# A change to a kernel

A Trainium2 kernel in raw Bass for eight cores. Each change is traced through the code before it is run; then its result is given, and at the end why.

## The inputs

From the reference program:

~~~python
D_MODEL = 1024
BATCH = 1
SEQ = 16384
DEPTH = 1
HEAD_DIM = 64
ATTN_GROUPS = ((128, 1), (512, 4), (2048, 16))
HEADS_PER_GROUP = 4
N_ATTN_HEADS = HEADS_PER_GROUP * len(ATTN_GROUPS)
ATTN_WIDTH = N_ATTN_HEADS * HEAD_DIM
ATTN_OUT_WIDTH = HEADS_PER_GROUP * HEAD_DIM
POOL_WINDOWS = (2, 4, 8, 16)
POOL_GROUP_WIDTH = D_MODEL // 16
POOL_WIDTH = POOL_GROUP_WIDTH * len(POOL_WINDOWS)
N_BRANCHES = 2
IN_WIDTH = 3 * ATTN_WIDTH + POOL_WIDTH + N_BRANCHES * D_MODEL
FFN_HIDDEN = -(-8 * D_MODEL // (3 * 256)) * 256
ROPE_THETA = 10000.0
EPS = 1e-6
NEG_INF = -1e30
kernel_name = "hybrid_dilated_attn_pool_gated_swiglu"
def setup_inputs(seed: int = 0) -> dict:
    key = jax.random.key(seed)
    ks = jax.random.split(key, 13)
    f32 = jnp.float32
    def w(k, shape, fan_in):
        return jax.random.normal(k, shape, f32) * (fan_in ** -0.5)
    def gain(k, n):
        return 1.0 + 0.1 * jax.random.normal(k, (DEPTH, n), f32)
    return {
        "x": jax.random.normal(ks[0], (BATCH, SEQ, D_MODEL), f32),
        "g_pre_mix": gain(ks[1], D_MODEL),
        "w_in": w(ks[2], (DEPTH, D_MODEL, IN_WIDTH), D_MODEL),
        "w_pool_mix": w(ks[3], (DEPTH, len(POOL_WINDOWS), POOL_GROUP_WIDTH, POOL_GROUP_WIDTH), POOL_GROUP_WIDTH),
        "pool_scale": gain(ks[4], POOL_WIDTH),
        "w_proj_attn": w(ks[5], (DEPTH, ATTN_OUT_WIDTH, D_MODEL), ATTN_OUT_WIDTH),
        "w_proj_pool": w(ks[6], (DEPTH, POOL_WIDTH, D_MODEL), POOL_WIDTH),
        "w_out": w(ks[7], (DEPTH, D_MODEL, D_MODEL), D_MODEL),
        "g_post_mix": gain(ks[8], D_MODEL),
        "g_pre_ffn": gain(ks[9], D_MODEL),
        "w_gate_up": w(ks[10], (DEPTH, D_MODEL, 2 * FFN_HIDDEN), D_MODEL),
        "w_down": w(ks[11], (DEPTH, FFN_HIDDEN, D_MODEL), FFN_HIDDEN),
        "g_post_ffn": gain(ks[12], D_MODEL),
    }
~~~

## The kernel

This version passes the check below. Parts that the changes do not touch are left out, as marked.

~~~python
import numpy as np
import concourse.bass as bass
import concourse.mybir as mybir
from concourse.bass_utils import run_bass_kernel_spmd
F32 = mybir.dt.float32
BF16 = mybir.dt.bfloat16
AF = mybir.ActivationFunctionType
ALU = mybir.AluOpType
NCORES = 8
S = 16384
D = 1024
T = S // NCORES
NT = T // 128
HT = 2048
FF = 2816
NJ = FF // 128
EPS = 1e-6
KB = 1024
# ... lines 19 to 32 left out
    def wait(self, *evs):
        for ev in evs:
            if ev is None:
                continue
            if isinstance(ev, (list, tuple)):
                self.wait(*ev)
                continue
            key = id(ev.sem)
            if self.seen.get(key, 0) >= ev.val:
                continue
            self.seen[key] = ev.val
            sem, val = ev.sem, ev.val
            self.meta.append(("wait", id(sem), val))
            self.ops.append(lambda e, sem=sem, val=val: e.wait_ge(sem, val))
    def op(self, fn, waits=(), signal=True):
        self.wait(*waits)
        if signal:
            self.count += 1
            sem, val = self.sem, self.count
            self.meta.append(("inc", id(sem), 1))
            self.ops.append(lambda e, fn=fn, sem=sem: fn(e).then_inc(sem, 1))
            return Ev(sem, val)
        self.ops.append(lambda e, fn=fn: fn(e))
        return None
    def last(self):
        return Ev(self.sem, self.count) if self.count else None
    def dma(self, out, in_, dsem, waits=(), **kw):
        self.wait(*waits)
        dsem.count += 16
        sem = dsem.sem
        self.meta.append(("inc", id(sem), 16))
        self.ops.append(lambda e, out=out, in_=in_, sem=sem, kw=kw: e.dma_start(out=out, in_=in_, **kw).then_inc(sem, 16))
        return Ev(sem, dsem.count)
# ... lines 66 to 69 left out
class Prog:
# ... lines 71 to 76 left out
        self.sp = Eng("sync")
# ... lines 78 to 88 left out
    def dsem(self, name):
        return DSem(self.new_sem(name))
    def sb(self, name, shape, dtype, off):
        esz = 2 if dtype == BF16 else 4
        n = 1
        for s_ in shape[1:]:
            n *= s_
        assert off % 32 == 0, (name, off)
        assert off + n * esz <= ARENA_BYTES, (name, off, n * esz)
        self.nsb += 1
        return self.nc.alloc_sbuf_tensor_at("%s_%d" % (name, self.nsb), list(shape), dtype, offset=ARENA_BASE + off)
    def barrier(self):
        evs = [e.last() for e in self.cengs]
        for e in self.engs:
            e.wait(*evs)
    def check_deadlock(self):
# ... lines 105 to 107 left out
        while progress:
            progress = False
            for e in self.engs:
                while pos[e.name] < len(e.meta):
                    kind, sid, val = e.meta[pos[e.name]]
                    if kind == "wait":
                        if semv.get(sid, 0) >= val:
# ... lines 115 to 118 left out
                    else:
                        semv[sid] = semv.get(sid, 0) + val
# ... lines 121 to 125 left out
    def run(self):
        self.check_deadlock()
        nc = self.nc
        with nc.Block() as block:
            @block.tensor
            def _(e):
# ... lines 132 to 134 left out
            def _(e):
# ... lines 136 to 138 left out
            def _(e):
# ... lines 140 to 142 left out
            def _(e):
# ... lines 144 to 146 left out
            def _(e):
# ... lines 148 to 153 left out
class Ring:
    def __init__(self, items):
        self.items = list(items)
        self.free = [None] * len(self.items)
        self.i = 0
    def get(self):
        k = self.i % len(self.items)
        self.i += 1
        return k, self.items[k], self.free[k]
    def release(self, k, ev):
        self.free[k] = ev
def build_program(taps=(), stop_after=None):
    nc = bass.Bass("TRN2", target_bir_lowering=False)
    def din(name, shape, dt=F32):
        return nc.dram_tensor(name, list(shape), dt, kind="ExternalInput").ap()
    xh = din("xh", [HT, D])
    xo = din("xo", [T, D])
    wq_d = din("wq", [6, 128, 8, 128])
    wk_d = din("wk", [6, 128, 8, 128])
    wv_d = din("wv", [3, 128, 8, 256])
    wu_d = din("wu", [2, 128, 8, 128])
    wg_d = din("wg", [8, 128, 2, 8, 128])
    wmix_d = din("wmix", [4, 64, 64])
# ... lines 177 to 188 left out
    cos_d = din("cost", [128, HT + T])
    sin_d = din("sint", [128, HT + T])
    ident_d = din("ident", [128, 128])
    rotm_d = din("rotm", [128, 128])
    masks_d = din("masks", [128, 3, 512])
# ... lines 194 to 198 left out
    P = Prog(nc)
    pe, act, dve, pool, sp = P.pe, P.act, P.dve, P.pool, P.sp
    d_tap = P.dsem("d_tap")
    def tap(name, ap):
        if name not in tap_d:
            return
        P.barrier()
        nd = len(tap_d[name].shape)
        idx = tuple(slice(None) for _ in range(nd))
        evt = sp.dma(tap_d[name][idx], ap, d_tap)
        for e_ in P.engs:
            e_.wait(evt)
    def finish():
        P.barrier()
# ... lines 213 to 215 left out
    pscm = nc.psum_tensor("ps", [128, 8, 512], F32)
    ps = pscm.__enter__()
    bank_free = [None] * 8
# ... lines 219 to 224 left out
    ident = P.sb("ident", [128, 128], BF16, take(256))
    rotm = P.sb("rotm", [128, 128], BF16, take(256))
    masks = P.sb("masks", [128, 3, 512], BF16, take(3072))
    gpre = P.sb("gpre", [128, 8], F32, take(32))
    gffn = P.sb("gffn", [128, 8], F32, take(32))
    pscale = P.sb("pscale", [128, 2], F32, take(8))
    invw = P.sb("invw", [128, 2], F32, take(8))
    invc = P.sb("invc", [128, 2, 16], F32, take(128))
    uh = P.sb("uh", [128, 2, 16], F32, take(128))
    ssA = P.sb("ssA", [128, 48], F32, take(192))
    msA = P.sb("msA", [128, 48], F32, take(192))
    rsA = P.sb("rsA", [128, 48], F32, take(192))
    nhalf = P.sb("nhalf", [128, 1], F32, take(64))
    onesb = P.sb("onesb", [128, 64], BF16, take(128))
    wmixb = P.sb("wmixb", [128, 2, 128], BF16, take(512))
    assert o <= 6 * KB + 512, o
    o = 7 * KB
    R_HT = take(32 * KB)
    R_K = take(35328)
    R_Q = take(24 * KB)
    R_V = take(36480)
    R_W = take(24 * KB)
    R_WS = take(8 * KB)
    R_ST = take(17 * KB)
    R_ZT = take(8 * KB)
    R_YP = take(8 * KB)
    R_PT = take(4 * KB)
    R_END = o
    assert o + 2 * KB <= ARENA_BYTES, o
    hT = P.sb("hT", [128, 8, 2048], BF16, R_HT)
    kT = [P.sb("kT0", [128, 2, 2176], BF16, R_K),
          P.sb("kT1", [128, 2, 2560], BF16, R_K + 8704),
          P.sb("kT2", [128, 2, 4096], BF16, R_K + 8704 + 10240)]
    KOFF = [1920, 1536, 0]
    qT = P.sb("qT", [128, 6, 2048], BF16, R_Q)
    R_X = R_V + 8 * KB
    v_part = [(0, 16, P.sb("vA0", [128, 16, 4, 64], BF16, R_V)), (16, 48, P.sb("vA1", [128, 32, 4, 64], BF16, R_X)),
              (48, 69, P.sb("vA2", [128, 21, 4, 64], BF16, R_X + 16512))]
    def v_blk(blk):
        for lo, hi, t in v_part:
            if lo <= blk < hi:
                return t[:, blk - lo, :, :]
    d_c = P.dsem("d_const")
    act.dma(gpre[:, :], gpre_d[:, :], d_c)
    act.dma(gffn[:, :], gffn_d[:, :], d_c)
    act.dma(pscale[:, :], pscale_d[:, :], d_c)
    act.dma(invw[:, :], invw_d[:, :], d_c)
    ev_const = act.dma(invc[:, :, :], invc_d[:, :, :], d_c)
    ev_ms1 = dve.op(lambda e: e.memset(nhalf[:, :], -0.5))
    ev_ms3 = dve.op(lambda e: e.memset(onesb[:, :], 1.0))
    ev_ms4 = dve.op(lambda e: e.memset(wmixb[:, :, :], 0.0))
    pool.wait(ev_ms1)
    dve.wait(ev_const)
# ... lines 278 to 321 stand in the diff
        if rstd_mode["act"]:
            e1 = act.op(lambda e: e.activation(out=msA[:, col:col + 1], in_=ssA[:, col:col + 1], func=AF.Sqrt, scale=1.0 / D, bias=EPS), waits=[ev_ss])
            return dve.op(lambda e: e.reciprocal(out=rsA[:, col:col + 1], in_=msA[:, col:col + 1]), waits=[e1])
        e1 = pool.op(lambda e: e.tensor_scalar(out=msA[:, col:col + 1], in0=ssA[:, col:col + 1], scalar1=1.0 / D, scalar2=EPS,
# ... lines 326 to 336 stand in the diff
        jl = junks if jl is None else jl
        st = junk_st if st is None else st
        k = st["i"] % 2
        st["i"] += 1
        ev = act.op(lambda e: e.activation(out=jl[k][:, :], in_=in_ap, func=AF.Square, accum_out=ssA[:, col:col + 1]),
# ... lines 342 to 410 stand in the diff
        pe.wait(fr, bank_free[bank], *extra_waits)
        ev = None
        for k in range(8):
            ev = pe.op(lambda e, k=k: e.matmul(ps[:, bank, 0:n], lhsT=wfn(k), rhs=rhsfn(k), start=(k == 0), stop=(k == 7)),
# ... lines 415 to 502 stand in the diff
        for k in range(8):
# ... lines 504 to 511 stand in the diff
        pj_ring.release(k_, ev2)
        bank_free[bank] = ev2
        return ev2
    def blk_idx(g, s_, m):
        if g == 0:
            return 48 if m == 0 else m - 1
# ... lines 518 to 611 stand in the diff
        if c == 0:
            return eng.op(lambda e: e.tensor_tensor(out=Z[64:128, 3:L], in0=Y[64:128, 3:L], in1=Y[64:128, 1:L - 2], op=ALU.add), waits=[e1])
        e2 = eng.op(lambda e: e.tensor_tensor(out=Z[:, 3:L], in0=Y[:, 3:L], in1=Y[:, 1:L - 2], op=ALU.add), waits=[e1])
        e3 = eng.op(lambda e: e.tensor_tensor(out=Y[:, 7:L], in0=Z[:, 7:L], in1=Z[:, 3:L - 4], op=ALU.add), waits=[e2])
# ... lines 616 to 632 stand in the diff
        elif g == 1:
            cols = slice(512 * (m - 1) + s_, 512 * m, 4)
        else:
            cols = slice(s_, 2048, 16)
        v_block(wvr, g, lambda k: hT[:, k, cols], blk_idx(g, s_, m), evac=evac)
    for n in range(16):
        v_own(0, 0, 1 + n)
# ... lines 640 to 646 stand in the diff
        bank_free[bank] = ev2
    acc = P.sb("acc", [128, 2, 2, 2048], F32, R_W)
    PT = [P.sb("PT%d" % i, [128, 2, 512], BF16, off) for i, off in enumerate((R_YP, R_YP + 2 * KB, R_END))]
    pt_free = [None, None, None]
# ... lines 651 to 657 stand in the diff
            kb = 4 * s_ + slot + m
            return slice(kb * 128, (kb + 1) * 128), blk_idx(0, 0, kb)
        if g == 1:
            return slice(s_ * 640 + 128 * (slot + m), s_ * 640 + 128 * (slot + m + 1)), blk_idx(1, s_, slot + m)
        r = 4 * s_ + slot
        return slice(r * 256 + 128 * m, r * 256 + 128 * (m + 1)), blk_idx(2, r, m)
    def att_scores(u):
        g, s_, half, pr = units[u]
        ks, (b0, b1), frS = s_ring.get()
        pe.wait(frS, bank_free[b0], bank_free[b1])
        for sl in range(2):
            slot = 2 * half + sl
            qs = slice((4 * s_ + slot) * 128, (4 * s_ + slot + 1) * 128)
            for prev in range(2):
                kc, _ = kcol(g, s_, slot, prev)
                col = slice((2 * prev + sl) * 128, (2 * prev + sl + 1) * 128)
                for hf in range(2):
                    ev = pe.op(lambda e, hf=hf, bank=(b0, b1)[hf], qs=qs, kc=kc, col=col: e.matmul(
                        ps[:, bank, col], lhsT=kT[g][64 * hf:64 * hf + 64, pr, kc], rhs=qT[64 * hf:64 * hf + 64, 2 * g + pr, qs], start=True, stop=True),
                        signal=(sl == 1 and prev == 1 and hf == 1))
        k3 = u % 3
        ev_e = act.op(lambda e: e.activation(out=PT[k3][:, :, :], in_=ps[:, b0:b0 + 2, :], func=AF.Exp, scale=0.125), waits=[ev, pt_free[k3]])
        s_ring.release(ks, ev_e)
        bank_free[b0] = ev_e
        bank_free[b1] = ev_e
        mv = 2 if g == 2 else (1 if half == 0 and (g == 1 or s_ == 0) else 0)
        att_ev[u] = dve.op(lambda e: e.tensor_tensor(out=PT[k3][:, :, :], in0=PT[k3][:, :, :], in1=masks[:, mv, :].unsqueeze(1).to_broadcast([128, 2, 512]),
                                                     op=ALU.mult), waits=[ev_e])
    def att_apply(u):
        g, s_, half, pr = units[u]
        k3 = u % 3
        ko, bank, frO = o_ring.get()
        pe.wait(frO, bank_free[bank], att_ev[u])
        for sl in range(2):
            for prev in (1, 0):
                _, blk = kcol(g, s_, 2 * half + sl, prev)
                col = slice((2 * prev + sl) * 128, (2 * prev + sl + 1) * 128)
# ... lines 695 to 698 left out
        for prev in (1, 0):
# ... lines 700 to 704 left out
        src = ps[:, bank, :].rearrange("p (n t) -> p n t", n=2)
        if g == 0:
            t0 = s_ * 512 + half * 256
            dst = acc[:, :, pr, t0:t0 + 256]
        elif g == 1:
            dst = acc[:, :, pr, s_ + 1024 * half:1024 * (half + 1):4]
        else:
            src = ps[:, bank, :].rearrange("p (n r a) -> p n r a", n=2, r=2)
            r0 = 4 * s_ + 2 * half
            dst = acc[:, :, pr, :].rearrange("p n (a r) -> p n r a", r=16)[:, :, r0:r0 + 2, :]
        if g == 0:
            ev2 = act.op(lambda e: e.activation(out=dst, in_=src, func=AF.Copy), waits=[ev, ev_z[0]])
            acc0[0] = ev2
        else:
            ev2 = dve.op(lambda e: e.tensor_tensor(out=dst, in0=src, in1=dst, op=ALU.add), waits=[ev, acc0[0]])
        o_ring.release(ko, ev2)
        bank_free[bank] = ev2
    units = [(g, s_, half, pr) for g in range(3) for s_ in range(4) for half in range(2) for pr in range(2)]
    att_ev = {}
    acc0 = [None]
    fill = {}
    for n in range(16):
        fill.setdefault(9 + n // 2, []).append(lambda n=n: v_own(1, n // 4, 1 + n % 4))
        fill.setdefault(17 + n * 3 // 4, []).append(lambda n=n: v_own(2, n, 1))
    for c in range(2):
        for b in range(4):
            fill.setdefault(2 + 4 * c + b if c == 0 else 8 + b // 2, []).insert(0, lambda c=c, b=b: pool_mix(c, b))
# ... lines 732 to 740 stand in the diff
            att_apply(u - 2)
        if u == 32:
            ev_v = pe.last()
    ev_attn = dve.last()
    tap("hT", hT[:, :, :])
    tap("qT", qT[:, :, :])
    tap("acc", acc[:, :, :, :])
    tap("ypool", ypool[:, :, :])
    if stop_after == "attn":
        return finish()
    wpa = P.sb("wpa", [128, 2, D], BF16, R_YP + 4 * KB)
    wpp = P.sb("wpp", [128, 2, D], BF16, R_PT)
    oT2 = P.sb("oT2", [128, 2, 2048], BF16, R_Q + 16 * KB)
    wgs = [P.sb("wgs0", [128, 2, 8, 128], BF16, R_ST + 8 * KB), P.sb("wgs1", [128, 2, 8, 128], BF16, R_V + 16 * KB)]
    d_wm2 = P.dsem("d_wm2")
    pool.dma(wpa[:, :, :], wpa_d[:, :, :], d_wm2, waits=[ev_v])
    ev_wp = pool.dma(wpp[:, :, :], wpp_d[:, :, :], d_wm2)
    d_wg = [P.dsem("d_wg%d" % i) for i in range(2)]
    ev_wg_next = pool.dma(wgs[0][:, :, :, :], wg_d[0], d_wg[0], waits=[ev_z[1]])
    for b in range(4):
        tok = slice(b * 512, (b + 1) * 512)
        ev_ln = act.op(lambda e, tok=tok: e.activation(out=acc[:, 1, :, tok], in_=acc[:, 1, :, tok], func=AF.Ln), waits=[ev_attn])
        ev_ex = act.op(lambda e, tok=tok: e.activation(out=acc[:, 1, :, tok], in_=acc[:, 1, :, tok], func=AF.Exp, scale=-1.0), waits=[ev_ln])
        dve.op(lambda e, tok=tok: e.tensor_tensor(out=oT2[:, :, tok], in0=acc[:, 0, :, tok], in1=acc[:, 1, :, tok], op=ALU.mult), waits=[ev_ex])
    P.barrier()
# ... lines 766 to 775 left out
    d_wo = P.dsem("d_wo")
# ... lines 777 to 780 left out
    for c in range(8):
        wb = c % 2
        ev_wg = ev_wg_next
        if c + 1 < 8:
            ev_wg_next = pool.dma(wgs[(c + 1) % 2][:, :, :, :], wg_d[c + 1], d_wg[(c + 1) % 2], waits=[wg_free[(c + 1) % 2]])
        if c == 1:
            for k in range(8):
                ev_wo = pool.dma(wout[:, k, :], wout_d[:, k, :], d_wo)
            ev_gp = sp.dma(gpost[:, :], gpost_d[:, :], P.dsem("d_gpost"))
        for b in range(4):
            ub = mu % 2
# ... lines 792 to 794 left out
            pe.wait(frm, bank_free[b1], bank_free[b2], bank_free[b3], bank_free[b4], ev_wg, ev_wp)
# ... lines 796 to 809 left out
            ea = act.op(lambda e, ub=ub, b1=b1: e.activation(out=sga[ub][:, :], in_=ps[:, b1, :], func=AF.Sigmoid), waits=[e1, sg_free[ub]])
            eb = act.op(lambda e, ub=ub, b2=b2: e.activation(out=sgp[ub][:, :], in_=ps[:, b2, :], func=AF.Sigmoid), waits=[e2])
            em1 = dve.op(lambda e, ub=ub, b3=b3: e.tensor_tensor(out=m1[ub][:, :], in0=ps[:, b3, :], in1=sga[ub][:, :], op=ALU.mult), waits=[ea, e3, m_free[ub]])
            em2 = dve.op(lambda e, ub=ub, b4=b4: e.tensor_tensor(out=m2[ub][:, :], in0=ps[:, b4, :], in1=sgp[ub][:, :], op=ALU.mult), waits=[eb, e4])
# ... lines 814 to 817 left out
            eo = pool.op(lambda e, ub=ub, c=c, tok=tok: e.tensor_tensor(out=mT[:, c, tok], in0=m1[ub][:, :], in1=m2[ub][:, :], op=ALU.add), waits=[em1, em2])
            m_free[ub] = eo
    P.barrier()
# ... lines 821 to 826 left out
    xin = [P.sb("xin%d" % i, [128, D], F32, R_ST + i * 4 * KB) for i in range(4)]
# ... lines 828 to 833 left out
    d_xi = [P.dsem("d_xi%d" % i) for i in range(4)]
    d_x1o = [P.dsem("d_x1o%d" % i) for i in range(3)]
# ... lines 836 to 844 left out
    def wout_stage1(i):
        b = i % 4
        ev_x = sp.dma(xin[b][:, :], xo[i * 128:(i + 1) * 128, :], d_xi[b], waits=[xin_free[b]])
        kp, pr_, frp = pair_ring.get()
        pe.wait(frp, bank_free[pr_[0]], bank_free[pr_[1]], ev_wo)
        ev = None
        for hf in range(2):
# ... lines 852 to 855 left out
    def norm_part(pr_, ev_mm, col, gvec, ev_g, b):
        yap = pair_ap(pr_)
        ev_sq = sq_accum(yap, col, [ev_mm], junks2, junk_st2)
        ev_rs = rstd_chain(ev_sq, col)
        ev_t = dve.op(lambda e: e.scalar_tensor_tensor(out=tb[b][:, :], in0=yap, scalar=rsA[:, col:col + 1], in1=gvec[:, :], op0=ALU.mult, op1=ALU.mult),
                      waits=[ev_rs, tb_free[b], ev_g])
        return ev_t
    def add_part(ev_t, xres, ev_xres, outbuf, out_free, b):
        ev_o = pool.op(lambda e: e.tensor_tensor(out=outbuf[:, :], in0=tb[b][:, :], in1=xres[:, :], op=ALU.add), waits=[ev_t, ev_xres, out_free])
        tb_free[b] = ev_o
        return ev_o
    def norm_res(pr_, ev_mm, col, gvec, ev_g, xres, ev_xres, outbuf, out_free, b):
        ev_t = norm_part(pr_, ev_mm, col, gvec, ev_g, b)
        ev_o = add_part(ev_t, xres, ev_xres, outbuf, out_free, b)
        return ev_t, ev_o
    def wout_stage2a(st):
        (i, b, kp, pr_, ev_mm, ev_x) = st
        col = ss_col[0] % 48
# ... lines 874 to 876 left out
        bank_free[pr_[0]] = ev_t
        bank_free[pr_[1]] = ev_t
        return (i, b, ev_t, ev_x)
    def wout_stage2add(st):
        (i, b, ev_t, ev_x) = st
        xb = i % 3
        ev_o = add_part(ev_t, xin[b], ev_x, x1b[xb], x1b_free[xb], i % 3)
        xin_free[b] = ev_o
        ev_st = sp.dma(x1s_d[i * 128:(i + 1) * 128, :], x1b[xb][:, :], d_x1o[xb], waits=[ev_o])
        x1_store_ev[i] = ev_st
        return (i, xb, ev_o, ev_st)
    def wout_stage2b1(st):
        (i, b, ev_o, ev_st) = st
        col2 = ss_col[0] % 48
        ss_col[0] += 1
        ev_sq = sq_accum(x1b[b][:, :], col2, [ev_o], junks2, junk_st2)
        ev_rs = rstd_chain(ev_sq, col2)
        return (i, b, ev_st, col2, ev_rs)
    def wout_stage2b2(st):
        (i, b, ev_st, col2, ev_rs) = st
        b2 = i % 2
        ev_xs = act.op(lambda e: e.activation(out=xs2[b2][:, :], in_=x1b[b][:, :], func=AF.Copy, scale=rsA[:, col2:col2 + 1]), waits=[ev_rs, xs2_free[b2]])
        x1b_free[b] = [ev_xs, ev_st]
        k_, bank, fr = tr_ring2.get()
        psb = ps[:, bank, :].bitcast(BF16).rearrange("p (k t) -> p k t", k=8)
        pe.wait(ev_xs, fr, bank_free[bank])
        ev_tr = None
# ... lines 904 to 906 left out
        ev_ev = dve.op(lambda e: e.tensor_tensor(out=hT[:, :, i * 128:(i + 1) * 128], in0=psb, in1=gffn[:, :].unsqueeze(2).to_broadcast([128, 8, 128]), op=ALU.mult),
                       waits=[ev_tr])
        tr_ring2.release(k_, ev_ev)
        bank_free[bank] = ev_ev
    wgu_boot = [P.sb("wgub%d" % i, [128, 2, 8, 128], BF16, R_Q + i * 4 * KB) for i in range(2)]
    d_gub = [P.dsem("d_gub%d" % i) for i in range(2)]
    boot_ev = [pool.dma(wgu_boot[i][:, :, :, :], wgu_d[i], d_gub[i]) for i in range(2)]
    d_wd = P.dsem("d_wd")
# ... lines 915 to 950 left out
        hf, j = loads[idx]
# ... lines 952 to 956 left out
    for hf in range(2):
# ... lines 958 to 1017 left out
    half = 32
# ... lines 1019 to 1021 left out
    cos = np.cos(ang).astype(np.float32)
    sin = np.sin(ang).astype(np.float32)
# ... lines 1024 to 1038 left out
    wq = chunks(w_in[:, 0:768], 128)
    wk = chunks(w_in[:, 768:1536], 128)
    wv = chunks(w_in[:, 1536:2304], 256)
    wu = chunks(w_in[:, 2304:2560], 128)
# ... lines 1043 to 1045 left out
    wmix = np.ascontiguousarray(np.asarray(w_pool_mix, f)[0])
# ... lines 1047 to 1056 left out
    gpre = fm(g_pre_mix[0])
# ... lines 1058 to 1063 left out
    invw = np.ascontiguousarray((1.0 / wpart).astype(f).reshape(2, 128).T)
    C, Sn = _rope_tables()
    ident = np.eye(128, dtype=f)
    rotm = np.zeros((128, 128), f)
# ... lines 1068 to 1079 left out
        masks = np.stack([np.concatenate([mC, mC, m0, m1], axis=1) for m0, m1 in ((mP, mP), (mH, mP), (mH, mH))], axis=1)
        xo = x[c * T:(c + 1) * T]
# ... lines 1082 to 1084 left out
        invc = np.ascontiguousarray((1.0 / cnt).astype(f).reshape(2, 128, 16).transpose(1, 0, 2))
        m = dict(common)
        m.update(xh=np.ascontiguousarray(xh_), xo=np.ascontiguousarray(xo), masks=masks, invc=invc,
                 cost=np.ascontiguousarray(C[:, c * T:c * T + HT + T]), sint=np.ascontiguousarray(Sn[:, c * T:c * T + HT + T]))
# ... lines 1089 to 1098 left out
~~~

## The check

Each version is built for the chip and then run in the instruction-level simulator with its race detector on. The run must end, and the outputs must be finite and agree with the reference within bounds. A version can fail by a data race, a semaphore race, a deadlock, NaN or inf, wrong values, a read of memory that it has not written, or a refusal by the build. The simulator fills memory that was never written with NaN and refuses most reads of bytes that still belong to an earlier tile. The race detector takes semaphore waits and drains, with what follows from them, as order. Queue order serves between TensorE's matmuls and transposes, except in the row-tile case below; on another engine it does not order a compute instruction's write after an earlier compute instruction's read, whatever the distance. It also counts as data races, when nothing orders them, two engines on one PSUM bank and 32-partition quadrant, reads included; two matmuls from different row tiles of one tiling mode into one bank and quadrant; and two Pool instructions in which different Q7 cores both read or both write the same 16 partitions, the cores being counted from each operand's start partition. A wait on an engine's compute instruction covers its earlier compute instructions. Most reads of SBUF or PSUM bytes last written under another tensor's name are refused, padding included.

## Change 1, to the kernel above

~~~diff
--- before.py
+++ after.py
@@ -278,44 +278,22 @@
     wqk = P.sb("wqk", [128, 12, 8, 128], BF16, R_W)
     wvr = P.sb("wvr", [128, 3, 8, 256], BF16, R_YP)
     wu_t = [P.sb("wu%d" % i, [128, 8, 128], BF16, R_WS + i * 2 * KB) for i in range(2)]
-    pq = []
-    pq_sem = {}
-    pq_ev = {}
-    pq_left = {}
-    def pq_add(group, out, in_, waits=()):
-        if group not in pq_sem:
-            pq_sem[group] = P.dsem("d_pq_" + group)
-            pq_left[group] = 0
-        pq_left[group] += 1
-        pq.append((group, out, in_, waits))
-    def pq_issue(n=1):
-        for _ in range(n):
-            if not pq:
-                return
-            group, out, in_, waits = pq.pop(0)
-            pq_ev[group] = pool.dma(out, in_, pq_sem[group], waits=list(waits))
-            pq_left[group] -= 1
-    def pq_need(group):
-        while pq_left[group] > 0:
-            pq_issue(1)
-        return pq_ev[group]
-    pq_add("ident", ident[:, :], ident_d[:, :])
-    pq_add("rotm", rotm[:, :], rotm_d[:, :])
-    for c in (10, 11):
-        pq_add("wk2", wqk[:, c, :, :], wk_d[c - 6])
-    for g in range(3):
-        pq_add("wv", wvr[:, g, :, :], wv_d[g])
-    for c in (8, 9, 6, 7):
-        pq_add("wk%d" % ((c - 6) // 2), wqk[:, c, :, :], wk_d[c - 6])
-    for c in range(2):
-        pq_add("wu", wu_t[c][:, :, :], wu_d[c])
-    for c in range(6):
-        pq_add("wq", wqk[:, c, :, :], wq_d[c])
-    pq_add("masks", masks[:, :, :], masks_d[:, :, :])
-    for g in range(4):
-        c, hf = g // 2, g % 2
-        pq_add("wmix", wmixb[64 * hf:64 * hf + 64, c, 64 * hf:64 * hf + 64], wmix_d[g, :, :], waits=[ev_ms4])
-    pe.wait(pq_need("ident"))
+    wld_ev = {}
+    wld_sem = {}
+    def wload(group, out, in_, waits=()):
+        if group not in wld_sem:
+            wld_sem[group] = P.dsem("d_w_" + group)
+        wld_ev[group] = pool.dma(out, in_, wld_sem[group], waits=list(waits))
+    def load_wk(g):
+        for c in (6 + 2 * g, 7 + 2 * g):
+            wload("wk%d" % g, wqk[:, c, :, :], wk_d[c - 6])
+    def load_wv(g):
+        wload("wv%d" % g, wvr[:, g, :, :], wv_d[g])
+    def load_wq(g):
+        for c in (2 * g, 2 * g + 1):
+            wload("wq%d" % g, wqk[:, c, :, :], wq_d[c])
+    wload("ident", ident[:, :], ident_d[:, :])
+    pe.wait(wld_ev["ident"])
     ss_col = [0]
     rstd_mode = {"act": False}
     def rstd_chain(ev_ss, col):
@@ -326,11 +304,11 @@
                                                op0=ALU.mult, op1=ALU.add), waits=[ev_ss])
         e2 = pool.op(lambda e: e.tensor_tensor(out=rsA[:, col:col + 1], in0=msA[:, col:col + 1], in1=nhalf[:, :], op=ALU.pow), waits=[e1])
         return e2
-    NXB = 4
-    NXB_MAX = 10
-    xst = [P.sb("xst%d" % i, [128, D], F32, (R_ST + i * 4 * KB) if i < 2 else (R_ZT + (i - 2) * 4 * KB)) for i in range(NXB)]
-    xst += [P.sb("xst%d" % (4 + i), [128, D], F32, R_HT + i * 4 * KB) for i in range(NXB_MAX - NXB)]
+    NXB = 10
+    xst = [P.sb("xst%d" % i, [128, D], F32, (R_ST + i * 4 * KB) if i < 2 else (R_ZT + (i - 2) * 4 * KB)) for i in range(4)]
+    xst += [P.sb("xst%d" % (4 + i), [128, D], F32, R_HT + i * 4 * KB) for i in range(NXB - 4)]
     xsb = [P.sb("xsb%d" % i, [128, D], BF16, R_ST + 8 * KB + i * 2 * KB) for i in range(2)]
+    xsb.append(P.sb("xsb2", [128, D], BF16, R_END))
     junks = [P.sb("junk%d" % i, [128, D], BF16, R_ST + 12 * KB + i * 2 * KB) for i in range(2)]
     junk_st = {"i": 0, "ev": [None, None]}
     def sq_accum(in_ap, col, waits, jl=None, st=None):
@@ -342,69 +320,47 @@
                     waits=list(waits) + [st["ev"][k]])
         st["ev"][k] = ev
         return ev
-    d_x = [P.dsem("d_x%d" % i) for i in range(NXB_MAX)]
-    xst_free = [None] * NXB_MAX
-    pa_nxb = [NXB]
-    xsb_free = [None, None]
+    d_x = [P.dsem("d_x%d" % i) for i in range(NXB)]
+    xst_free = [None] * NXB
+    xsb_free = [None, None, None]
     tr_ring = Ring([0, 1])
-    pa_state = {"q": [], "n": 0, "lag": 1}
-    def pa_stage2(pd):
-        (xin, xb, col, ev_rs, gvec, dst, dst_col, b2, n) = pd
-        if n % 2 == 0 or pa_state.get("all_act"):
-            ev_xs = act.op(lambda e: e.activation(out=xsb[b2][:, :], in_=xin[:, :], func=AF.Copy, scale=rsA[:, col:col + 1]),
-                           waits=[ev_rs, xsb_free[b2]])
+    hTh = P.sb("hTh", [128, 8, 2048], BF16, R_Q)
+    NTH = HT // 128
+    xld, xnorm, hev = {}, {}, {}
+    def x_buf(i):
+        return i % NXB if i < NTH else (i - NTH) % 4
+    def x_load(i):
+        xb = x_buf(i)
+        src = xh[i * 128:(i + 1) * 128, :] if i < NTH else xo[(i - NTH) * 128:(i - NTH + 1) * 128, :]
+        xld[i] = sp.dma(xst[xb][:, :], src, d_x[xb], waits=[xst_free[xb]])
+    def x_sq(i):
+        col = ss_col[0] % 48
+        ss_col[0] += 1
+        ev_sq = sq_accum(xst[x_buf(i)][:, :], col, [xld[i]])
+        xnorm[i] = (col, rstd_chain(ev_sq, col))
+    def x_tr(i, on_act):
+        xb, b3 = x_buf(i), i % 3
+        col, ev_rs = xnorm[i]
+        if on_act:
+            ev_xs = act.op(lambda e: e.activation(out=xsb[b3][:, :], in_=xst[xb][:, :], func=AF.Copy, scale=rsA[:, col:col + 1]),
+                           waits=[ev_rs, xsb_free[b3]])
         else:
-            ev_xs = dve.op(lambda e: e.tensor_scalar(out=xsb[b2][:, :], in0=xin[:, :], scalar1=rsA[:, col:col + 1], scalar2=None, op0=ALU.mult),
-                           waits=[ev_rs, xsb_free[b2]])
+            ev_xs = dve.op(lambda e: e.tensor_scalar(out=xsb[b3][:, :], in0=xst[xb][:, :], scalar1=rsA[:, col:col + 1], scalar2=None, op0=ALU.mult),
+                           waits=[ev_rs, xsb_free[b3]])
         xst_free[xb] = ev_xs
         k_, bank, fr = tr_ring.get()
         psb = ps[:, bank, :].bitcast(BF16).rearrange("p (k t) -> p k t", k=8)
-        pe.wait(ev_xs, fr, bank_free[bank])
-        ev_tr = None
+        pe.wait(ev_xs, fr)
         for k in range(8):
-            ev_tr = pe.op(lambda e, k=k: e.transpose(out=psb[:, k, :], in_=xsb[b2][:, k * 128:(k + 1) * 128], identity=ident[:, :]),
+            ev_tr = pe.op(lambda e, k=k: e.transpose(out=psb[:, k, :], in_=xsb[b3][:, k * 128:(k + 1) * 128], identity=ident[:, :]),
                           signal=(k == 7))
-        xsb_free[b2] = ev_tr
-        ev_ev = dve.op(lambda e: e.tensor_tensor(out=dst[:, :, dst_col:dst_col + 128], in0=psb,
-                                                 in1=gvec[:, :].unsqueeze(2).to_broadcast([128, 8, 128]), op=ALU.mult), waits=[ev_tr])
+        xsb_free[b3] = ev_tr
+        dst, c0 = (hTh, i * 128) if i < NTH else (hT, (i - NTH) * 128)
+        ev_ev = dve.op(lambda e: e.tensor_tensor(out=dst[:, :, c0:c0 + 128], in0=psb,
+                                                 in1=gpre[:, :].unsqueeze(2).to_broadcast([128, 8, 128]), op=ALU.mult), waits=[ev_tr])
         tr_ring.release(k_, ev_ev)
         bank_free[bank] = ev_ev
-        return ev_ev
-    def pa_issue_load(src_rows, idx):
-        xb = idx % pa_nxb[0]
-        return sp.dma(xst[xb][:, :], src_rows, d_x[xb], waits=[xst_free[xb]])
-    def norm_transpose_tile(ev_ld, gvec, dst, dst_col, idx):
-        xb = idx % pa_nxb[0]
-        xin = xst[xb]
-        col = ss_col[0] % 48
-        ss_col[0] += 1
-        ev_sq = sq_accum(xin[:, :], col, [ev_ld])
-        ev_rs = rstd_chain(ev_sq, col)
-        n = pa_state["n"]
-        pa_state["n"] += 1
-        pa_state["q"].append((xin, xb, col, ev_rs, gvec, dst, dst_col, n % 2, n))
-        while len(pa_state["q"]) > pa_state["lag"]:
-            pa_stage2(pa_state["q"].pop(0))
-    def pa_flush():
-        while pa_state["q"]:
-            pa_stage2(pa_state["q"].pop(0))
-    def phase_a(src, ntiles, gvec, dst, between=None, pq_from=0, nxb=NXB, lag=1):
-        pa_nxb[0] = nxb
-        pa_state["lag"] = lag
-        NXB = nxb
-        lds = {}
-        for i in range(min(NXB - lag, ntiles)):
-            lds[i] = pa_issue_load(src[i * 128:(i + 1) * 128, :], i)
-        for i in range(ntiles):
-            if i >= pq_from:
-                pq_issue(2 if len(pq) > 12 else 1)
-            norm_transpose_tile(lds[i], gvec, dst, i * 128, i)
-            j = i + NXB - lag
-            if j < ntiles:
-                lds[j] = pa_issue_load(src[j * 128:(j + 1) * 128, :], j)
-            if between is not None:
-                between(i)
-        pa_flush()
+        hev[i] = ev_ev
     pj_ring = Ring([2, 3, 4, 5, 6, 7])
     def proj_fm(wfn, rhsfn, n, extra_waits=()):
         k_, bank, fr = pj_ring.get()
@@ -415,88 +371,69 @@
                        signal=(k == 7))
         return k_, bank, ev
     RS = R_V + 8 * KB
-    cs = [[P.sb("cos%d" % i, [128, 512], F32, RS + 0 * KB + i * 2 * KB), P.sb("sin%d" % i, [128, 512], F32, RS + 4 * KB + i * 2 * KB)]
-          for i in range(2)]
+    cs = [[P.sb("cos%d" % i, [128, 512], F32, RS + i * 4 * KB), P.sb("sin%d" % i, [128, 512], F32, RS + i * 4 * KB + 2 * KB)] for i in range(2)]
     qb_t = [P.sb("qb%d" % i, [128, 512], BF16, RS + 8 * KB + i * KB) for i in range(2)]
     t1_t = [P.sb("t1_%d" % i, [128, 512], F32, RS + 10 * KB + i * 2 * KB) for i in range(2)]
     assert RS + 14 * KB <= R_X + 16512
     t2_t = [P.sb("t2b_%d" % i, [128, 512], F32, R_WS + 4 * KB + i * 2 * KB) for i in range(2)]
     d_cs = [P.dsem("d_cs%d" % i) for i in range(2)]
     cs_free = [None, None]
-    cs_i = [0]
-    def load_tables(col0, n=512):
-        b = cs_i[0] % 2
-        cs_i[0] += 1
-        sp.dma(cs[b][0][:, 0:n], cos_d[:, col0:col0 + n], d_cs[b], waits=[cs_free[b]])
-        ev = sp.dma(cs[b][1][:, 0:n], sin_d[:, col0:col0 + n], d_cs[b])
-        return b, ev
+    cs_left = [0, 0]
+    def load_tables(b, col0, nuse):
+        assert cs_left[b] == 0
+        cs_left[b] = nuse
+        sp.dma(cs[b][0][:, :], cos_d[:, col0:col0 + 512], d_cs[b], waits=[cs_free[b]])
+        return b, sp.dma(cs[b][1][:, :], sin_d[:, col0:col0 + 512], d_cs[b])
+    DIL = (1, 4, 16)
     def q_dst(c, b):
         g = c // 2
         if g == 0:
             return qT[:, c, b * 512:(b + 1) * 512]
-        if g == 1:
-            return (qT[:, c, :].rearrange("p (r L) -> p r L", r=4)[:, :, b * 128:(b + 1) * 128], 4)
-        return (qT[:, c, :].rearrange("p (r L) -> p r L", r=16)[:, :, b * 32:(b + 1) * 32], 16)
+        n = 512 // DIL[g]
+        return qT[:, c, :].rearrange("p (r L) -> p r L", r=DIL[g])[:, :, b * n:(b + 1) * n]
     def k_dst(g, pr, e0, n):
         if g == 0:
             return kT[0][:, pr, e0 - KOFF[0]:e0 - KOFF[0] + n]
-        if g == 1:
-            j0 = (e0 - KOFF[1]) // 4
-            return (kT[1][:, pr, :].rearrange("p (r L) -> p r L", r=4)[:, :, j0:j0 + n // 4], 4)
-        a0 = e0 // 16
-        return (kT[2][:, pr, :].rearrange("p (r L) -> p r L", r=16)[:, :, a0:a0 + n // 16], 16)
+        j0 = (e0 - KOFF[g]) // DIL[g]
+        return kT[g][:, pr, :].rearrange("p (r L) -> p r L", r=DIL[g])[:, :, j0:j0 + n // DIL[g]]
     rope_state = {"pending": None, "u": 0, "qb_free": [None, None], "t1_free": [None, None], "t2_free": [None, None]}
-    def rope_finish(pd):
-        (ub, n, bankA, kA, evA, ev_qb, csb, ev_cs, dst, users) = pd
+    def rope_flush():
+        pd = rope_state["pending"]
+        rope_state["pending"] = None
+        if pd is None:
+            return
+        (ub, n, g, bankA, kA, evA, ev_qb, csb, t0, ev_cs, dst) = pd
         kB, bankB, frB = pj_ring.get()
         ev_rot = pe.op(lambda e: e.matmul(ps[:, bankB, 0:n], lhsT=rotm[:, :], rhs=qb_t[ub][:, 0:n], start=True, stop=True),
-                       waits=[ev_qb, frB, bank_free[bankB]])
+                       waits=[ev_qb, frB, bank_free[bankB], wld_ev["rotm"]])
         rope_state["qb_free"][ub] = ev_rot
-        ev_t1 = dve.op(lambda e: e.tensor_tensor(out=t1_t[ub][:, 0:n], in0=ps[:, bankA, 0:n], in1=cs[csb][0][:, 0:n], op=ALU.mult),
-                       waits=[evA, ev_cs, rope_state["t1_free"][ub]])
-        ev_t2 = dve.op(lambda e: e.tensor_tensor(out=t2_t[ub][:, 0:n], in0=ps[:, bankB, 0:n], in1=cs[csb][1][:, 0:n], op=ALU.mult),
+        ev_t1 = dve.op(lambda e: e.tensor_tensor(out=t1_t[ub][:, 0:n], in0=ps[:, bankA, 0:n], in1=cs[csb][0][:, t0:t0 + n], op=ALU.mult),
+                       waits=[evA, ev_qb, ev_cs, rope_state["t1_free"][ub]])
+        ev_t2 = dve.op(lambda e: e.tensor_tensor(out=t2_t[ub][:, 0:n], in0=ps[:, bankB, 0:n], in1=cs[csb][1][:, t0:t0 + n], op=ALU.mult),
                        waits=[ev_rot, rope_state["t2_free"][ub]])
         pj_ring.release(kA, ev_t1)
         bank_free[bankA] = ev_t1
         pj_ring.release(kB, ev_t2)
         bank_free[bankB] = ev_t2
-        if isinstance(dst, tuple):
-            dst_ap, rr = dst
-            i0 = t1_t[ub][:, 0:n].rearrange("p (j r) -> p r j", r=rr)
-            i1 = t2_t[ub][:, 0:n].rearrange("p (j r) -> p r j", r=rr)
-            ev_o = pool.op(lambda e: e.tensor_tensor(out=dst_ap, in0=i0, in1=i1, op=ALU.add), waits=[ev_t1, ev_t2])
-        else:
-            ev_o = pool.op(lambda e: e.tensor_tensor(out=dst, in0=t1_t[ub][:, 0:n], in1=t2_t[ub][:, 0:n], op=ALU.add), waits=[ev_t1, ev_t2])
+        cs_free[csb] = ev_t2
+        cs_left[csb] -= 1
+        i0, i1 = t1_t[ub][:, 0:n], t2_t[ub][:, 0:n]
+        if g:
+            i0, i1 = (t.rearrange("p (j r) -> p r j", r=DIL[g]) for t in (i0, i1))
+        ev_o = pool.op(lambda e: e.tensor_tensor(out=dst, in0=i0, in1=i1, op=ALU.add), waits=[ev_t1, ev_t2])
         rope_state["t1_free"][ub] = ev_o
         rope_state["t2_free"][ub] = ev_o
-        users.append(ev_t2)
-        return ev_o
-    def rope_unit(wfn, rhsfn, n, csb, ev_cs, dst, users, extra_waits=()):
+        rope_state["out"] = ev_o
+    def rope_unit(chunk, src, n, g, tab, dst, waits, t0=0):
         u = rope_state["u"]
         rope_state["u"] += 1
         ub = u % 2
-        kA, bankA, evA = proj_fm(wfn, rhsfn, n, extra_waits)
-        if rope_state.get("qb_dve"):
-            ev_qb = dve.op(lambda e: e.tensor_copy(out=qb_t[ub][:, 0:n], in_=ps[:, bankA, 0:n]), waits=[evA, rope_state["qb_free"][ub]])
-        else:
-            ev_qb = act.op(lambda e: e.activation(out=qb_t[ub][:, 0:n], in_=ps[:, bankA, 0:n], func=AF.Copy),
-                           waits=[evA, rope_state["qb_free"][ub]])
-        prev = rope_state["pending"]
-        rope_state["pending"] = (ub, n, bankA, kA, [evA, ev_qb], ev_qb, csb, ev_cs, dst, users)
-        if prev is not None:
-            return rope_finish(prev)
-        return None
-    def rope_flush():
-        prev = rope_state["pending"]
-        rope_state["pending"] = None
-        if prev is not None:
-            return rope_finish(prev)
-        return None
-    hTh = P.sb("hTh", [128, 8, 2048], BF16, R_Q)
-    phase_a(xh, HT // 128, gpre, hTh, pq_from=9, nxb=NXB_MAX, lag=2)
-    pe.wait(dve.last())
-    vflip = [0]
-    def v_block(wv_tile, g, tok_ap_fn, blk, extra_waits=(), evac=None):
+        k_, bank, ev = proj_fm(lambda k: wqk[:, chunk, k, :], lambda k: src[:, k, :], n, waits)
+        ev_qb = act.op(lambda e: e.activation(out=qb_t[ub][:, 0:n], in_=ps[:, bank, 0:n], func=AF.Copy),
+                       waits=[ev, rope_state["qb_free"][ub]])
+        rope_flush()
+        rope_state["pending"] = (ub, n, g, bank, k_, ev, ev_qb, tab[0], t0, tab[1], dst)
+    def v_block(wv_tile, g, tok_ap_fn, blk, extra_waits=(), evac="act"):
         k_, bank, fr = pj_ring.get()
         pe.wait(fr, bank_free[bank], *extra_waits)
         ev = None
@@ -504,8 +441,7 @@
             ev = pe.op(lambda e, k=k: e.matmul(ps[:, bank, 0:256], lhsT=tok_ap_fn(k), rhs=wv_tile[:, g, k, :], start=(k == 0), stop=(k == 7)),
                        signal=(k == 7))
         src = ps[:, bank, 0:256].rearrange("p (h d) -> p h d", h=4)
-        vflip[0] += 1
-        if evac == "act" or (evac is None and vflip[0] % 2):
+        if evac == "act":
             ev2 = act.op(lambda e: e.activation(out=v_blk(blk), in_=src, func=AF.Copy), waits=[ev])
         else:
             ev2 = dve.op(lambda e: e.tensor_copy(out=v_blk(blk), in_=src), waits=[ev])
@@ -518,94 +454,134 @@
         if g == 1:
             return 49 + s_ if m == 0 else 16 + 4 * s_ + (m - 1)
         return 53 + s_ if m == 0 else 32 + s_
-    users = []
-    items = []
-    blk_state = {}
-    def it_tables(col0, n=512):
-        def f():
-            blk_state["cs"] = load_tables(col0, n)
-        return f
-    def it_rope(wfn, rhsfn, n, dst, ew):
-        def f():
-            csb, ev_cs = blk_state["cs"]
-            rope_unit(wfn, rhsfn, n, csb, ev_cs, dst, users, extra_waits=ew())
-        return f
-    def it_endblk():
-        def f():
+    def k_halo(tab, g, e0, n, t0=0):
+        return [lambda pr=pr: rope_unit(6 + 2 * g + pr, hTh[:, :, e0:e0 + n], n, g, tab, k_dst(g, pr, e0, n),
+                                        [wld_ev["wk%d" % g], [hev[t] for t in range(e0 // 128, (e0 + n) // 128)]], t0) for pr in range(2)]
+    def v_halo(g, r, evac):
+        v_block(wvr, g, lambda k: hTh[:, k, KOFF[g] + r:2048:DIL[g]], blk_idx(g, r, 0), extra_waits=[wld_ev["wv%d" % g]], evac=evac)
+    for i in range(4):
+        x_load(i)
+    k2 = [k_halo(load_tables(0, 0, 2), 2, 0, 512)]
+    for i in range(4, NXB):
+        x_load(i)
+    k2.append(k_halo(load_tables(1, 512, 2), 2, 512, 512))
+    wplan = {0: lambda: load_wk(2), 1: lambda: wload("rotm", rotm[:, :], rotm_d[:, :]), 4: lambda: load_wv(2),
+             8: lambda: load_wk(1), 10: lambda: load_wv(1), 12: lambda: load_wk(0), 14: lambda: load_wv(0)}
+    for s_ in range(NTH + 2):
+        if s_ < NTH:
+            x_sq(s_)
+            if s_ in wplan:
+                wplan[s_]()
+        i = s_ - 2
+        if i < 0:
+            continue
+        x_tr(i, i % 3 == 0)
+        if i + NXB < NTH:
+            x_load(i + NXB)
+        if i >= 10 and i < 14:
+            x_load(NTH + i - 10)
+        if i > 4 and i % 4 in (1, 2):
+            k2[i // 4 - 1][i % 4 - 1]()
+        if i > 4 and i % 4 == 3:
             rope_flush()
-            cs_free[blk_state["cs"][0]] = users[-1]
-        return f
-    for b in range(4):
-        items.append(it_tables(b * 512))
-        for pr in range(2):
-            items.append(it_rope(lambda k, pr=pr: wqk[:, 10 + pr, k, :], lambda k, b=b: hTh[:, k, b * 512:(b + 1) * 512], 512,
-                                 k_dst(2, pr, b * 512, 512), lambda: [pq_need("wk2"), pq_need("rotm")]))
-        if b == 3:
-            for pr in range(2):
-                items.append(it_rope(lambda k, pr=pr: wqk[:, 8 + pr, k, :], lambda k: hTh[:, k, 1536:2048], 512,
-                                     k_dst(1, pr, 1536, 512), lambda: [pq_need("wk1")]))
-        items.append(it_endblk())
-    items.append(it_tables(1920, 128))
-    for pr in range(2):
-        items.append(it_rope(lambda k, pr=pr: wqk[:, 6 + pr, k, :], lambda k: hTh[:, k, 1920:2048], 128, kT[0][:, pr, 0:128], lambda: [pq_need("wk0")]))
-    items.append(it_endblk())
-    items.append(lambda: v_block(wvr, 0, lambda k: hTh[:, k, 1920:2048], blk_idx(0, 0, 0), extra_waits=[pq_need("wv")], evac="dve"))
-    for rho in range(4):
-        items.append(lambda rho=rho: v_block(wvr, 1, lambda k, rho=rho: hTh[:, k, 1536 + rho:2048:4], blk_idx(1, rho, 0), extra_waits=[pq_need("wv")], evac="dve"))
+            if i == 7:
+                k2.append(k_halo(load_tables(0, 1024, 2), 2, 1024, 512))
+            if i == 11:
+                tab3 = load_tables(1, 1536, 6)
+                k2.append(k_halo(tab3, 2, 1536, 512))
+    for f in k2[3]:
+        f()
+    k1 = k_halo(tab3, 1, 1536, 512)
+    k0 = k_halo(tab3, 0, 1920, 128, 384)
+    for c in range(2):
+        wload("wu", wu_t[c][:, :, :], wu_d[c])
+    for g in (2, 1, 0):
+        load_wq(g)
+    wload("masks", masks[:, :, :], masks_d[:, :, :])
+    for g in range(4):
+        c, hf = g // 2, g % 2
+        wload("wmix", wmixb[64 * hf:64 * hf + 64, c, 64 * hf:64 * hf + 64], wmix_d[g, :, :], waits=[ev_ms4])
+    rstd_mode["act"] = True
+    own = NTH
+    own_next = [0]
+    def own_tile():
+        n = own_next[0]
+        own_next[0] += 1
+        if n < NT:
+            x_sq(own + n)
+        if 1 <= n <= NT:
+            x_tr(own + n - 1, True)
+            if n + 3 < NT:
+                x_load(own + n + 3)
+        return n >= NT
     for r in range(16):
-        items.append(lambda r=r: v_block(wvr, 2, lambda k, r=r: hTh[:, k, r:2048:16], blk_idx(2, r, 0), extra_waits=[pq_need("wv")], evac="dve"))
-    def it_u(c):
-        def f():
-            k_, bank, ev = proj_fm(lambda k, c=c: wu_t[c][:, k, :], lambda k: hTh[:, k, 2032:2048], 16, extra_waits=[pq_need("wu")])
-            ev2 = dve.op(lambda e, c=c, bank=bank: e.tensor_copy(out=uh[:, c, :], in_=ps[:, bank, 0:16]), waits=[ev])
-            pj_ring.release(k_, ev2)
-            bank_free[bank] = ev2
-        return f
+        v_halo(2, r, "dve")
+        if r == 2:
+            rope_flush()
+            tab_own = load_tables(0, HT, 12)
+        if r % 3 == 2:
+            own_tile()
+    for f in k1:
+        f()
+        own_tile()
+    for r in range(4):
+        v_halo(1, r, "dve")
+        if r == 1:
+            rope_flush()
+    own_tile()
+    for f in k0:
+        f()
+    v_halo(0, 0, "dve")
+    own_tile()
+    rope_flush()
     for c in range(2):
-        items.append(it_u(c))
-    def between(i):
-        for _ in range(3):
-            if items:
-                items.pop(0)()
-    pa_state["all_act"] = True
-    rope_state["qb_dve"] = True
-    rstd_mode["act"] = True
-    phase_a(xo, NT, gpre, hT, between=between)
-    while items:
-        items.pop(0)()
-    pa_state["all_act"] = False
-    rope_state["qb_dve"] = False
-    rstd_mode["act"] = False
-    P.barrier()
-    users = []
-    for b in range(4):
-        csb, ev_cs = load_tables(HT + b * 512)
-        for c in range(12):
-            if c < 6:
-                dst = q_dst(c, b)
-            else:
-                dst = k_dst((c - 6) // 2, (c - 6) % 2, HT + b * 512, 512)
-            rope_unit(lambda k, c=c: wqk[:, c, k, :], lambda k, b=b: hT[:, k, b * 512:(b + 1) * 512], 512, csb, ev_cs, dst, users,
-                      extra_waits=[pq_need("wq")])
-        rope_flush()
-        cs_free[csb] = users[-1]
-    P.barrier()
+        k_, bank, ev = proj_fm(lambda k, c=c: wu_t[c][:, k, :], lambda k: hTh[:, k, 2032:2048], 16, [wld_ev["wu"]])
+        ev2 = dve.op(lambda e, c=c, bank=bank: e.tensor_copy(out=uh[:, c, :], in_=ps[:, bank, 0:16]), waits=[ev])
+        pj_ring.release(k_, ev2)
+        bank_free[bank] = ev2
+    ev_hTh = pe.last()
+    pool.wait(ev_hTh)
     L = 2064
-    X = P.sb("X", [128, 2, L], F32, R_X)
-    Yc = [P.sb("Y0", [128, L], F32, R_W), P.sb("Y1", [128, L], F32, R_ST)]
-    Zc = [P.sb("Z0", [128, L], F32, R_W + 8256), P.sb("Z1", [128, L], F32, R_ST + 8256)]
+    X = P.sb("X", [128, 2, L], F32, R_ST)
+    Yc = [P.sb("Y0", [128, L], F32, R_W), P.sb("Y1", [128, L], F32, R_X)]
+    Zc = [P.sb("Z0", [128, L], F32, R_W + 8256), P.sb("Z1", [128, L], F32, R_X + 8256)]
     zT = P.sb("zT", [128, 2, 2048], BF16, R_ZT)
     ypool = zT
-    ev_X = []
+    ev_X = [[], []]
+    def u_unit(c, b):
+        k_, bank, ev = proj_fm(lambda k: wu_t[c][:, k, :], lambda k: hT[:, k, b * 512:(b + 1) * 512], 512)
+        ev2 = act.op(lambda e: e.activation(out=X[:, c, 16 + b * 512:16 + (b + 1) * 512], in_=ps[:, bank, 0:512], func=AF.Copy),
+                     waits=[ev])
+        pj_ring.release(k_, ev2)
+        bank_free[bank] = ev2
+        ev_X[c].append(ev2)
+    tiles_done = False
+    for b in range(4):
+        tab = tab_own
+        for n, c in enumerate((10, 6, 11, 8, 7, 9, 4, 0, 5, 2, 1, 3)):
+            g = c // 2 % 3
+            dst = q_dst(c, b) if c < 6 else k_dst(g, c % 2, HT + b * 512, 512)
+            rope_unit(c, hT[:, :, b * 512:(b + 1) * 512], 512, g, tab, dst,
+                      [wld_ev["w%s%d" % ("q" if c < 6 else "k", g)], [hev[own + 4 * b + t] for t in range(4)]])
+            if n == 0 and b < 3:
+                tab_own = load_tables((b + 1) % 2, HT + (b + 1) * 512, 12)
+            if n % 3 == 2 and not tiles_done:
+                tiles_done = own_tile()
+                if tiles_done:
+                    act.wait(pe.last())
+                    dve.wait(pe.last(), act.last())
+            if b == 3 and n % 2 == 1:
+                u_unit(n // 2 % 2, n // 4)
+    assert tiles_done
+    rope_flush()
+    rstd_mode["act"] = False
     for c in range(2):
-        evh = dve.op(lambda e, c=c: e.tensor_copy(out=X[:, c, 0:16], in_=uh[:, c, :]))
-        for b in range(4):
-            k_, bank, ev = proj_fm(lambda k, c=c: wu_t[c][:, k, :], lambda k, b=b: hT[:, k, b * 512:(b + 1) * 512], 512)
-            ev2 = act.op(lambda e, c=c, b=b, bank=bank: e.activation(out=X[:, c, 16 + b * 512:16 + (b + 1) * 512], in_=ps[:, bank, 0:512], func=AF.Copy),
-                         waits=[ev])
-            pj_ring.release(k_, ev2)
-            bank_free[bank] = ev2
-        ev_X.append([evh, ev2])
+        u_unit(c, 3)
+        ev_X[c].append(dve.op(lambda e, c=c: e.tensor_copy(out=X[:, c, 0:16], in_=uh[:, c, :])))
+    ev_qk = pe.last()
+    dve.wait(ev_qk)
+    pool.wait(ev_qk, dve.last())
+    pe.wait(rope_state["out"])
     def window_sums(eng, c):
         Y, Z = Yc[c], Zc[c]
         e1 = eng.op(lambda e: e.tensor_tensor(out=Y[:, 1:L], in0=X[:, c, 1:L], in1=X[:, c, 0:L - 1], op=ALU.add), waits=ev_X[c])
@@ -616,17 +592,20 @@
         return eng.op(lambda e: e.tensor_tensor(out=Z[64:128, 15:L], in0=Y[64:128, 15:L], in1=Y[64:128, 7:L - 8], op=ALU.add), waits=[e3])
     def window_means(c, ev_sum):
         evz = []
-        for (p0, p1, Sx) in ((0, 64, Yc[c]), (64, 128, Zc[c])):
-            ez = dve.op(lambda e, p0=p0, p1=p1, Sx=Sx: e.scalar_tensor_tensor(out=zT[p0:p1, c, :], in0=Sx[p0:p1, 16:L], scalar=invw[p0:p1, c:c + 1],
-                                                                             in1=X[p0:p1, c, 16:L], op0=ALU.mult, op1=ALU.subtract),
-                        waits=[ev_sum] + ev_X[c])
-            ez1 = dve.op(lambda e, p0=p0, p1=p1, Sx=Sx: e.tensor_tensor(out=Sx[p0:p1, 16:32], in0=Sx[p0:p1, 16:32], in1=invc[p0:p1, c, :], op=ALU.mult),
-                         waits=[ez])
-            evz.append(dve.op(lambda e, p0=p0, p1=p1, Sx=Sx: e.tensor_tensor(out=zT[p0:p1, c, 0:16], in0=Sx[p0:p1, 16:32], in1=X[p0:p1, c, 16:32], op=ALU.subtract),
-                              waits=[ez1]))
-        return evz
-    ev_z = [window_means(0, window_sums(dve, 0)), None]
-    ev_sum1 = window_sums(pool, 1)
+        def half(p0, p1, Sx, t0, t1):
+            ez = dve.op(lambda e: e.scalar_tensor_tensor(out=zT[p0:p1, c, t0:t1], in0=Sx[p0:p1, 16 + t0:16 + t1], scalar=invw[p0:p1, c:c + 1],
+                                                         in1=X[p0:p1, c, 16 + t0:16 + t1], op0=ALU.mult, op1=ALU.subtract), waits=[ev_sum] + ev_X[c])
+            if t0 == 0:
+                ez1 = dve.op(lambda e: e.tensor_tensor(out=Sx[p0:p1, 16:32], in0=Sx[p0:p1, 16:32], in1=invc[p0:p1, c, :], op=ALU.mult), waits=[ez])
+                ez = dve.op(lambda e: e.tensor_tensor(out=zT[p0:p1, c, 0:16], in0=Sx[p0:p1, 16:32], in1=X[p0:p1, c, 16:32], op=ALU.subtract), waits=[ez1])
+            evz.append(ez)
+        return evz, [lambda p0=p0, p1=p1, Sx=Sx, t0=t0: half(p0, p1, Sx, t0, t0 + 1024)
+                     for (p0, p1, Sx) in ((0, 64, Yc[c]), (64, 128, Zc[c])) for t0 in (0, 1024)]
+    ev_z0, steps0 = window_means(0, window_sums(dve, 0))
+    for f in steps0:
+        f()
+    ev_z1, steps1 = window_means(1, window_sums(pool, 1))
+    ev_z = [ev_z0, ev_z1]
     def v_own(g, s_, m, evac="act"):
         if g == 0:
             cols = slice((m - 1) * 128, m * 128)
@@ -640,7 +619,7 @@
     def pool_mix(c, b):
         k_, bank, fr = pj_ring.get()
         ev = pe.op(lambda e: e.matmul(ps[:, bank, 0:512], lhsT=wmixb[:, c, :], rhs=zT[:, c, b * 512:(b + 1) * 512], start=True, stop=True),
-                   waits=[fr, bank_free[bank], pq_need("wmix"), ev_z[c]])
+                   waits=[fr, bank_free[bank], wld_ev["wmix"], ev_z[c]])
         ev2 = act.op(lambda e: e.activation(out=ypool[:, c, b * 512:(b + 1) * 512], in_=ps[:, bank, 0:512], func=AF.Copy,
                                             scale=pscale[:, c:c + 1]), waits=[ev])
         pj_ring.release(k_, ev2)
@@ -651,7 +630,7 @@
     s_ring = Ring([(0, 1), (2, 3)])
     o_ring = Ring([4, 5])
     pj_ring = Ring([6, 7])
-    dve.wait(pq_need("masks"))
+    dve.wait(wld_ev["masks"])
     def kcol(g, s_, slot, prev):
         m = 0 if prev else 1
         if g == 0:
@@ -732,9 +711,10 @@
     for u in range(len(units) + 2):
         if u < len(units):
             att_scores(u)
-        if u == 6:
-            ev_z[1] = window_means(1, ev_sum1)
-            act.wait(ev_z[1])
+        if 4 <= u < 8:
+            steps1[u - 4]()
+            if u == 7:
+                act.wait(ev_z1)
         for f in fill.get(u, ()):
             f()
         if u >= 2:
~~~

### Trace

**Step 1. Inventory in diff order.**
- Weight queue: `pq_*` becomes `wload`, with one `d_w_*` semaphore per group.
- Staging: `NXB` is 10, `xsb` gains a third buffer at `R_END`.
- Norm/transpose: `x_load`, `x_sq`, `x_tr`; halo tiles go to `hTh`, own tiles to `hT`; banks 0 and 1.
- Rope: tables at `RS + 4i KB`, a use count `cs_left`, one `rope_flush`, column offset `t0`.
- Schedule: halo projections inside the halo loop, own tiles inside projections, both barriers gone.
- Pool branch: `X` moves to `R_ST`, `Y1`/`Z1` to `R_X`; means are split into halves.
- Attention: `steps1` runs at u=4..7.

**Step 2. Weight events.** Is an event read before it exists, or at a partial count? `wk2` is issued at s_=0, `rotm` at s_=1, first used at i=5. The lambdas of `k_halo` look up `wld_ev` when called. A two-DMA group is waited at 32, `wmix` at 64, single loads at 16, so every wait is for the full total. `wq*` and `wu` are issued before their first use. `wv2`, `wv1`, `wv0` are each waited in `v_halo`, which also covers `v_own` on the PE queue.

**Step 3. Staging slots.** Halo tiles 0..9 use slots 0..9. At i=0..5 `x_load(i + 10)` waits `xst_free[i]`, set just before by `x_tr(i)`. That event follows the square, because `ev_xs` waits `ev_rs`, which waits `ev_sq`. At i=10..13 tiles 16..19 take slots 0..3, just freed. In `own_tile`, n=1 transposes tile 16 and loads tile 20 into slot 0; n=12 loads tile 31, the last. Each slot has its own semaphore, and the earlier load was waited on before reuse. `xsb` is guarded by `xsb_free`. Dropping `bank_free[bank]` in `x_tr` loses nothing: banks 0 and 1 have no other user here, and `fr` holds the last evacuation.

**Step 4. `hT` over `xst4..9`.** Own tile 0 writes `hT` where slots 4..9 were read, the last by tiles 14 and 15. Tile 14 is scaled on DVE, tile 15 on ACT. The DVE write waits `ev_tr` of tile 16, and PE had waited on `ev_xs` of 14, 15 and 16. The chain covers both engines' reads, DVE's own included, so queue order is not relied on.

**Step 5. Table counts.** Table 0 (2 uses): i=5, 6, flushed at 7, zero, reload. Table 1: i=9, 10, flushed at 11, reload with 6. Table 0 again: 13, 14, flushed at 15. The six uses are `k2[3]`, `k1`, `k0`, two each. `tab_own` loads table 0 at r=2. At b=0, n=0 table 1 is at zero after the flush behind `k0`. At b=1, n=0 the flush inside `rope_unit` retires b=0's twelfth unit before the load into table 0; b=2 is alike. No assertion fires. Each load waits `ev_t2`, which follows `ev_t1` on DVE. For `k0`, 1536+384=1920 is the right column.

**Step 6. Ring held across v blocks.** A pending rope bank is not yet released; can six gets return it? After `k2[3][1]` takes position p, the previous unit's rotation takes p+1, `v_halo` r=0..2 take p+2..p+4, the flush takes p+5 and releases p. Position p+6 then sees a fresh event. It is tight but correct. `k1` with two v blocks reaches q+5 while holding q+1. In b=3 a single `u_unit` sits between units.

**Step 7. Own tile schedule.** Calls before the b loop: r=2,5,8,11,14, two in `k1`, two more, nine in all, so tiles up to own+7 are transposed. b=0 needs own+0..3 and b=1 own+4..7, both ready. b=0 makes calls n=9..12, b=1 n=13..16; the last returns True at own+15. b=2 and b=3 find every `hev` key. Norm columns reach 32 of 48.

**Step 8. Halo reads.** `k2[0]` runs after tile 5 and needs tiles 0..3; `k2[2]` after tile 13 needs 8..11. `k2[3]` waits 12..15, so PE has all of `hTh` before `v_halo`. Strides give 128 columns for each group. `qT` overwrites `hTh` only through Pool, after `pool.wait(ev_hTh)`. `vA0` over the tail of `hTh` is evacuated behind later matmuls.

**Step 9. Rope writes.** `qb` waits the rotation of two units before, `t1`/`t2` wait Pool's add, and `ev_t1` waits `ev_qb`, so ACT and DVE do not share bank A. Group indices `c // 2 % 3` match weights and destinations. For g=1 the own key start is (2048-1536)/4=128, inside 640. All twelve chunks appear once.

**Step 10. `X` over staging.** `X` takes 16512 bytes of `R_ST`, over `xst0/1`, `xsb0/1` and the junk buffers. ACT writes it in b=3 over bytes ACT itself read, which queue order would not cover. `act.wait(pe.last())` after the last tile closes this: PE had waited on the final `ev_xs`, later than every square. `dve.wait(pe.last(), act.last())` covers DVE's `X[:, c, 0:16]` and `zT` over `xst2/3`. `uh` was copied by DVE; PE later waited its bank release and DVE waited PE, ordering the read. `u_unit` runs (0,0),(1,0),(0,1),(1,1),(0,2),(1,2), then block 3 twice: complete.

**Step 11. `Y`/`Z`.** `Y0`/`Z0` overwrite `wqk` after `dve.wait(ev_qk)`. `Y1` (R_X to +8256) covers the tables and the start of `qb0`; `pool.wait(ev_qk, dve.last())` covers PE and DVE. Do Pool's last two adds still read `t1`? `t1` is at +10240..14336, inside `Z1`, whose first write waits `e1`, a later Pool event that covers those adds. The final write at partitions 64..127 counts its cores from 64, but waits `e3`.

**Step 12. Attention.** `acc` covers `t2`, read by Pool; `pe.wait(rope_state["out"])` and then ACT's wait on PE order that. The four `steps0` fill `ev_z0` before use. `steps1` runs at u=4..7; `pool_mix(1, b)` starts at u=8. ACT waits `ev_z1` at u=7, before `v_own(1)` overwrites `Y1`/`Z1` at u=9. `PT[2]` over `xsb2` follows PE's scores. `wgs[0]` at `R_ST + 8 KB` now lies over `X`; its wait `ev_z[1]` follows both the DVE and, through `ev_sum`, the Pool reads. PSUM banks 0..7 pass on through `bank_free`.

**Step 13. Deadlock and space.** Every wait names an event already emitted, so no cycle can form. `xsb2` uses the asserted 2 KB at `R_END`, as `PT[2]` does. Five more weight semaphores do not threaten the 256 the Trainium skill gives per core.

**Step 14. Weighing.** No step left a fault open. The riskiest new access is ACT's write of `X` over buffers it had read itself, closed by `act.wait(pe.last())`; the next is Pool's `Z1` over `t1`, closed by `waits=[e1]`. The forecast is that the version should pass, the remaining doubt lying in an ordering missed among the removed barriers.

Verdict before the run: it passes the check (chance of passing: 86 in 100).

### Result

The version passed the check. It also gave the right result on a Trainium2 chip.

## Why change 1 passed

A near version failed with a data race:

~~~text
PsumBankConflict: PSUM bank conflict (core 0): DVE READ(ps) and the earlier PE WRITE(ps) both use PSUM bank 5, partitions 0-31, and nothing orders them: the earlier instruction is PE instruction #441 and engine DVE is only synchronized with PE instructions through #433.
Prior Instruction I-647 :  PE Matmult out=[dt.float32@ps_set+2560:[[4096, 128], [1, 128]]] in=[dt.bfloat16@hTh_43_85_set+16256:[[16384, 128], [1, 128]], dt.bfloat16@wqk_24_66_set+7040:[[12288, 128], [1, 128]]] start_tensor_calc=False stop_tensor_calc=True tile_size=(128, 128) tile_position=(0, 0)  update:S[p_tensor]++1
[cut]
~~~

From that version to this one:

~~~diff
--- before.py
+++ after.py
@@ -527,4 +527,6 @@
     for r in range(4):
         v_halo(1, r, "dve")
+        if r == 1:
+            rope_flush()
     own_tile()
     for f in k0:
~~~

The tightest place is the six-bank `pj_ring` while a rope unit is pending. `Ring.get()` returns whatever `free[k]` holds. A pending unit's bank gets a fresh event only in `rope_flush()`, after `ev_t1`, so at most five further gets may fall between. This rule comes from the code.

Counting gets from 0, `k1` takes 32 and 33 for its projections and 34 for the first rotation. Get 33 is bank 5. With the added lines, two v blocks take 35 and 36, and the flush takes 37 and releases bank 5. The remaining v blocks take 38 and 39, so get 39 waits for `ev_t1`.

Without them, four v blocks take 35 to 38, and the first `k0` projection takes 39, again bank 5, with a stale event. `rope_unit` calls `proj_fm` before `rope_flush()`, so the matmul can overwrite the bank before `ev_t1` reads it. The message fits: bank 5, `hTh` offset 16256 = 7·2048 + 1920, and `wqk` offset 7040 = 6·1024 + 7·128, the last matmul of the first `k0` projection. The DVE reader is likely `ev_t1` of the second `k1` unit, since the message does not name its instruction. PE #433 is the PE instruction just before the eight matmuls #434 to #441 of that projection: the last transpose of the `own_tile()` call that precedes `k0`, on which DVE waits through `ev_tr`.

The trace in hindsight. The forecast was right. Step 6 decided it: "`k1` with two v blocks reaches q+5 while holding q+1" recounts to gets 37 and 33, and the near version's bank 5 message confirms how tight that is.

Step 13 is false in "Five more weight semaphores": the old groups number 10 and the new 14, so four more. Step 2 is false for `rotm` in "first used at i=5": at i=5 nothing is pending, so its first use is the flush at i=6. Neither changes the verdict.

The pass settles the doubt left in step 14 about the removed barriers, as far as the checker's order rules go. The chip run gave the right result as well.

To carry over. When work is interleaved between a deferred unit and its flush on a shared PSUM ring, count the gets from the one the unit holds to the flush that releases it. If the ring comes round first, `get()` hands out the same bank with a stale event.
